# A change to a kernel

A Trainium2 kernel in Tile for eight cores. Each change is traced through the code before it is run; then its result is given, and at the end why.

## The inputs

From the reference program:

~~~python
D_MODEL = 1024
BATCH = 1
SEQ = 512
DEPTH = 2
N_EVEN = (DEPTH + 1) // 2
N_ODD = DEPTH // 2
EPS = 1e-6
N_MOD = 6
ATTN_WIDTH = D_MODEL // 2
HEAD_DIM = 64
N_HEADS = ATTN_WIDTH // HEAD_DIM
Q_PER_KV = 4
N_KV_HEADS = N_HEADS // Q_PER_KV
KV_WIDTH = N_KV_HEADS * HEAD_DIM
WINDOW = 128
BLOCK = 128
CONV_WIDTH = D_MODEL - ATTN_WIDTH
CONV_K = 3
IN_WIDTH = ATTN_WIDTH + 2 * KV_WIDTH + 3 * CONV_WIDTH
SPLITS = (ATTN_WIDTH,
          ATTN_WIDTH + KV_WIDTH,
          ATTN_WIDTH + 2 * KV_WIDTH,
          ATTN_WIDTH + 2 * KV_WIDTH + CONV_WIDTH,
          ATTN_WIDTH + 2 * KV_WIDTH + 2 * CONV_WIDTH)
MIX_OUT_WIDTH = ATTN_WIDTH + CONV_WIDTH
POOL_SIZES = (2, 4, 8, 16)
N_POOL_GROUPS = len(POOL_SIZES)
POOL_GROUP = D_MODEL // N_POOL_GROUPS
N_EXPERTS = 16
N_EXPERT_GROUPS = 4
EXPERTS_PER_GROUP = N_EXPERTS // N_EXPERT_GROUPS
TOP_K = 2
EXPERT_FF = 256
kernel_name = "hybrid_swa_conv_pool_grouped_moe_adaln"
_drawn_inputs = setup_float32
def setup_float32(seed: int = 0) -> dict:
    key = jax.random.key(0)
    ks = jax.random.split(key, 20)
    f32 = jnp.float32
    nrm = lambda k, shape, sc: jax.random.normal(k, shape, f32) * sc
    return {
        "x": nrm(ks[0], (BATCH, SEQ, D_MODEL), 1.0),
        "c": nrm(ks[1], (BATCH, D_MODEL), 1.0),
        "w_ada": nrm(ks[2], (DEPTH, D_MODEL, N_MOD * D_MODEL), 0.5 * D_MODEL ** -0.5),
        "b_ada": nrm(ks[3], (DEPTH, N_MOD * D_MODEL), 0.02),
        "norm_mix": 1.0 + nrm(ks[4], (DEPTH, D_MODEL), 0.05),
        "norm_ffn": 1.0 + nrm(ks[5], (DEPTH, D_MODEL), 0.05),
        "w_in": nrm(ks[6], (N_EVEN, D_MODEL, IN_WIDTH), D_MODEL ** -0.5),
        "w_out": nrm(ks[7], (N_EVEN, MIX_OUT_WIDTH, D_MODEL), MIX_OUT_WIDTH ** -0.5),
        "sinks": nrm(ks[8], (N_EVEN, N_HEADS), 0.5),
        "conv_w": nrm(ks[9], (N_EVEN, CONV_K, CONV_WIDTH), CONV_K ** -0.5),
        "w_pool": nrm(ks[10], (N_ODD, N_POOL_GROUPS, POOL_GROUP, POOL_GROUP), POOL_GROUP ** -0.5),
        "pool_scale": 1.0 + nrm(ks[11], (N_ODD, D_MODEL), 0.1),
        "w_router": nrm(ks[12], (D_MODEL, N_EXPERTS), D_MODEL ** -0.5),
        "b_router": nrm(ks[13], (N_EXPERTS,), 0.01),
        "w_gate": nrm(ks[14], (DEPTH, N_EXPERTS, D_MODEL, EXPERT_FF), D_MODEL ** -0.5),
        "w_up": nrm(ks[15], (DEPTH, N_EXPERTS, D_MODEL, EXPERT_FF), D_MODEL ** -0.5),
        "w_down": nrm(ks[16], (DEPTH, N_EXPERTS, EXPERT_FF, D_MODEL), EXPERT_FF ** -0.5),
        "norm_final": 1.0 + nrm(ks[17], (D_MODEL,), 0.05),
    }
def setup_float32(seed=0):
    import zlib
    import numpy as np
    out = dict(_drawn_inputs(seed))
    spreads = {}
    factors = {'sinks': 3.131}
    for name, (base, spread) in spreads.items():
        noise = np.random.default_rng([zlib.crc32(name.encode()), seed]).standard_normal(out[name].shape)
        drawn = base * np.exp(spread * noise) if base else spread * noise
        out[name] = __import__('jax').numpy.asarray(drawn.astype(out[name].dtype))
    for name, factor in factors.items():
        out[name] = (out[name] * factor).astype(out[name].dtype)
    return out
def setup_inputs():
    return {k: jnp.asarray(v).astype(jnp.bfloat16) for k, v in setup_float32(0).items()}
~~~

## The kernel

This version passes the check below. Parts that the changes do not touch are left out, as marked.

~~~python
from contextlib import ExitStack
import ml_dtypes
import numpy as np
import concourse.bass as bass
from concourse import mybir
BF = mybir.dt.bfloat16
F32 = mybir.dt.float32
I32 = mybir.dt.int32
U32 = mybir.dt.uint32
ALU = mybir.AluOpType
ACTF = mybir.ActivationFunctionType
X = mybir.AxisListType.X
GROUPS = [list(range(8))]
ALL8 = ("core_a", "core_b", "hbm")
EPS = 1e-6
NEG = -1.0e30
CAP = 32
SHARED = {"wada0": "s_wada", "wada1": "s_wada", "x": "s_x", "ysend": "s_x", "uT": "s_ut", "htok": "s_ut", "ht2": "s_ut",
          "hid": "s_hid", "cu": "s_cu", "xh": "s_cu", "h2": "s_cgs", "h3": "s_h3x", "hn": "s_hn", "win": "s_win", "wins": "s_wins", "junk0": "s_wins", "junk1": "s_hid", "gb": "s_gb",
          "h1": "s_h1", "h4": "s_h1", "xoT": "s_h3x", "h1sq": "s_sq", "h2sq": "s_sq", "h3sq": "s_sq",
          "h1b": "s_hb", "h2b": "s_hb", "h3b": "s_hb", "cgs": "s_cgs"}
def _order(tc, a, b, sync):
    cls = mybir.DependencyClass.Sync if sync else mybir.DependencyClass.NoSync
    tc.add_manual_dep(a.ins, b.ins.name, mybir.DependencyInfo(cls, mybir.DependencyReason.DATA), reason="order")
class _InOrder:
    def __init__(self, tc, engine):
        self.tc, self.engine, self.last = tc, engine, None
    def __getattr__(self, name):
        call = getattr(self.engine, name)
        def run(*args, **kw):
            inst = call(*args, **kw)
            if self.last is not None:
                _order(self.tc, inst, self.last, False)
            self.last = inst
            return inst
        return run
def input_shard_spec():
    return {
        "c": (None, ALL8),
        "w_ada": (None, ALL8, None),
        "w_gate": (None, ALL8, None, None),
        "w_up": (None, ALL8, None, None),
        "w_down": (None, ALL8, None, None),
    }
def _tables():
# ... lines 46 to 51 left out
    slot = (np.arange(4)[:, None] * 64 + np.arange(32)[None, :]).astype(np.float64)
    t["iotap"] = np.tile(slot.reshape(-1), (128, 1))
    p2 = np.zeros((2, 4, 2, 16))
    for b in range(2):
        p2[b] = slot[:, None, 16 * b:16 * b + 16]
    t["iotap2"] = np.tile(p2.reshape(-1), (128, 1))
    t["iota4"] = np.tile(np.arange(4), (128, 1))
    t["iota64"] = np.tile(np.arange(4) * 64, (128, 1))
# ... lines 60 to 63 left out
    t["mlt"] = np.tile(mlt.reshape(-1), (128, 1))
# ... lines 65 to 74 left out
def _attn_bias():
    i = np.arange(128)[:, None]
    j = np.arange(256)[None, :]
    dist = i + 128 - j
    ok = (dist >= 0) & (dist < 128)
    out = np.zeros((8, 128, 256), np.float32)
    for h in range(8):
        out[h] = np.where(ok, dist * 2.0 ** (-(h + 1.0)), -NEG)
    return out.reshape(8 * 128, 256)
# ... lines 84 to 99 left out
def kernel(tc, ins, outs):
    nc = tc.nc
    G, SP = nc.gpsimd, nc.sync
    T, V, S = _InOrder(tc, nc.tensor), _InOrder(tc, nc.vector), _InOrder(tc, nc.scalar)
    GO = _InOrder(tc, nc.gpsimd)
    out = outs[0]
    with tc.sbuf_pool(name="sb", bufs=1) as sb, tc.sbuf_pool(name="wk", bufs=2) as wk, \
            tc.psum_pool(name="pb", bufs=5) as pb, tc.psum_pool(name="pm", bufs=3) as pm, ExitStack() as stack:
        uid = [0]
        def st(shape, dt, name):
            uid[0] += 1
            tag = SHARED.get(name, "%s_%d" % (name, uid[0]))
            return sb.tile(shape, dt, name="%s_%d" % (name, uid[0]), tag=tag)
        def big(shape, dt=F32):
            return pb.tile(shape, dt, name="big", tag="big")
        def small(shape, dt=F32):
            return pm.tile(shape, dt, name="small", tag="small")
        def after(a, b, sync=True):
            _order(tc, a, b, sync)
        queue = []
        def load(depth=3, gate=None, **kw):
            d = SP.dma_start(**kw)
            if queue:
                after(d, queue[-1], sync=False)
            if depth and len(queue) >= depth:
                after(d, queue[-depth])
            if gate is not None:
                after(d, gate)
            if depth:
                queue.append(d)
            return d
        ada_in = [st([128, 8, n], F32, "adaall") for n in (16, 32, 48)]
# ... lines 132 to 139 left out
        free_sems = list(cc.sems)
        def send(dst, src, **pattern):
            sem = free_sems.pop(0)
            inc = cc.remote_dma_broadcast_einops(dst, src, remote_sem=sem, **pattern)
            cc.wait_inc(sem, inc, acquire=[dst])
# ... lines 145 to 149 left out
        S.dma_start(out=c_sb[:], in_=ins["c"][0, :].rearrange("(p o) -> p o", o=1))
        S.dma_start(out=ident_t[:], in_=ctab_d[:, 0:128])
        x_sb = st([128, 4, 1024], BF, "x")
        wada0 = st([128, 6144], BF, "wada0")
        def ldx(i):
            load(20, out=x_sb[:, i, :], in_=ins["x"][0, i * 128:(i + 1) * 128, :])
        def ldada0(i, **kw):
            load(out=wada0[:, i * 1024:(i + 1) * 1024], in_=ins["w_ada"][0, :, i * 1024:(i + 1) * 1024], **kw)
# ... lines 158 to 163 left out
        onesc = onesc_t[:]
        cu = st([128, 514], BF, "cu")
        V.memset(cu[:], 0.0)
        convw = st([128, 3], BF, "convw")
        V.memset(convw[:], 0.0)
        gs8s, gpays = [], []
        for l in range(2):
            g8 = st([64, 8], F32, "gs8")
            V.memset(g8[:], NEG)
            gs8s.append(g8)
            gp_ = st([16, 8, CAP], BF, "gpay")
            V.memset(gp_[:], 0.0)
            gpays.append(gp_)
        ldx(0)
        ldx(1)
        ldada0(0, depth=20)
        ldada0(1, depth=20)
        pid = SP.partition_id()
        kvh = SP.snap(pid // 4)
        ldx(2)
        ldx(3)
        rowsA = st([96, 128], BF, "rowsA")
        G.dma_start(out=rowsA[:], in_=ins["b_ada"][:, :].rearrange("l (r p) -> (l r) p", p=128))
        rowsB = st([48, 128], BF, "rowsB")
        for k, nm in enumerate(("norm_mix", "norm_ffn")):
            G.dma_start(out=rowsB[k * 16:(k + 1) * 16, :], in_=ins[nm][:, :].rearrange("l (r p) -> (l r) p", p=128))
        G.dma_start(out=rowsB[32:40, :], in_=ins["norm_final"][:].rearrange("(r p) -> r p", p=128))
        G.dma_start(out=rowsB[40:48, :], in_=ins["pool_scale"][0, :].rearrange("(r p) -> r p", p=128))
        win = st([128, 8, 3, 128], BF, "win")
        w_in = ins["w_in"][0]
        def ldwin(m, lo, o):
            load(20, out=win[:, :, m, lo:lo + 64], in_=w_in[:, bass.ds(o, 64)].rearrange("(k p) c -> p k c", p=128))
        ldwin(0, 0, pid * 64)
        ldwin(1, 0, kvh * 64 + 512)
        ldwin(0, 64, pid * 64 + 768)
        ldwin(1, 64, pid * 64 + 1280)
        ldwin(2, 0, kvh * 64 + 640)
        ldwin(2, 64, pid * 64 + 1792)
        bias_d = nc.inline_tensor(_attn_bias(), name="abias")
        abias = st([128, 256], F32, "abias")
        load(0, out=abias[:], in_=bias_d[bass.ds(pid * 128, 128), :])
        sink = st([128, 1], BF, "sink")
        load(0, out=sink[:], in_=ins["sinks"][0:1, bass.ds(pid, 1)].partition_broadcast(128).rearrange("p a b -> p (a b)"))
        load(0, out=convw[64:128, :], in_=ins["conv_w"][0][:, bass.ds(pid * 64, 64)].rearrange("k c -> c k"),
             allow_slow_non_contiguous=True)
        for i in range(2, 6):
            ldada0(i)
        load(0, out=cb[:], in_=ctab_d[:, 128:])
        xo = st([64, 1024], BF, "xo")
        load(0, out=xo[:], in_=ins["x"][0][bass.ds(pid * 64, 64), :])
        wr_b = st([128, 8, 16], BF, "wr_b")
        load(0, out=wr_b[:], in_=ins["w_router"][:, :].rearrange("(k p) e -> p k e", p=128))
        br_b = st([64, 16], BF, "br_b")
        load(0, out=br_b[:], in_=ins["b_router"][:].partition_broadcast(64))
        wout = st([128, 8, 1024], BF, "wout")
        for r in range(0, 8, 2):
            for k in range(2):
                load(4, out=wout[k * 64:(k + 1) * 64, r:r + 2, :],
                     in_=ins["w_out"][0, k * 512 + r * 64:k * 512 + (r + 2) * 64, :].rearrange("(r p) c -> p r c", p=64))
        wg = st([128, 2, 2, 8, 256], BF, "wg")
        wu = st([128, 2, 2, 8, 256], BF, "wu")
        wd = st([128, 2, 2, 2, 1024], BF, "wd")
        def ldup(l, gate=None):
            for k in range(0, 8, 4):
                for e in range(2):
                    load(out=wg[:, l, e, k:k + 4], gate=gate,
                         in_=ins["w_gate"][l, e, k * 128:(k + 4) * 128, :].rearrange("(k p) f -> p k f", p=128))
                    gate = None
                    load(out=wu[:, l, e, k:k + 4], in_=ins["w_up"][l, e, k * 128:(k + 4) * 128, :].rearrange("(k p) f -> p k f", p=128))
        def lddown(l, gate=None):
            for e in range(2):
                for f in range(2):
                    load(out=wd[:, l, e, f], gate=gate, in_=ins["w_down"][l, e, f * 128:(f + 1) * 128, :])
                    gate = None
        def cbs(k, p=128):
            return cb[0:p, off[k][0] - 128:off[k][1] - 128]
        ident = ident_t[:]
        dummy = st([128, 1], F32, "dummy")
        S.activation(out=dummy[:], in_=zer[:, 0:1], func=ACTF.Tanh)
        def warm(n, w=512):
            ps = small([128, 512])
            for _ in range(n):
                T.matmul(ps[:, 0:w], lhsT=zer[:, 0:128], rhs=zer[:, 0:w], start=True, stop=True)
        def rsqrt(dst, mean, on_pool=False):
            p = dst.shape[0]
            t = wk.tile([p, 1], F32, name="rs_t")
            (GO if on_pool else V).tensor_scalar(out=t[:], in0=mean, scalar1=EPS, scalar2=None, op0=ALU.add)
            GO.tensor_tensor(out=dst, in0=t[:], in1=mhalf[0:p, :], op=ALU.pow)
        cth = st([128, 1], F32, "cth")
        S.activation(out=cth[:], in_=c_sb[:], func=ACTF.Tanh, scale=0.5)
        cnd = st([128, 1], F32, "cnd")
        V.tensor_scalar(out=cnd[:], in0=cth[:], scalar1=0.5, scalar2=0.5, op0=ALU.mult, op1=ALU.add)
        cnd2 = st([128, 1], F32, "cnd2")
        V.tensor_tensor(out=cnd2[:], in0=cnd[:], in1=c_sb[:], op=ALU.mult)
        chl = st([128, 2], BF, "chl")
        V.tensor_copy(chl[:, 0:1], cnd2[:])
        V.tensor_tensor(out=chl[:, 1:2], in0=cnd2[:], in1=chl[:, 0:1], op=ALU.subtract)
# ... lines 261 to 263 left out
        gam = st([128, 48], F32, "gam")
        def ada_part(k, l, w, c0, c1):
            n = c1 - c0
            ps = small([128, n, 2])
            for i in range(n):
                T.matmul(ps[:, i, :], lhsT=w[:, (c0 + i) * 128:(c0 + i + 1) * 128], rhs=chl[:], start=True, stop=True)
            part = st([128, n], F32, "adap")
            V.tensor_reduce(out=part[:], in_=ps[:], axis=X, op=ALU.add)
            return part
        def ada_join(k, l, c0, c1):
            msl = mod[:, l * 48 + c0:l * 48 + c1]
            V.tensor_reduce(out=msl, in_=ada_in[k][:].rearrange("p r n -> p n r"), axis=X, op=ALU.add)
            V.tensor_tensor(out=msl, in0=msl, in1=badaT[:, l * 48 + c0:l * 48 + c1], op=ALU.add)
        def md(l, j):
            return mod[:, l * 48 + j * 8:l * 48 + j * 8 + 8]
        def scale_of(l, j, gcol, name):
            t = st([128, 8], F32, name)
            V.scalar_tensor_tensor(out=t[:], in0=md(l, j), scalar=1.0, in1=gam[:, gcol:gcol + 8], op0=ALU.add, op1=ALU.mult)
            return t
# ... lines 283 to 286 left out
        def moments(i):
            q = wk.tile([128, 2], F32, name="half_ss")
            if i < 3:
                if i % 2 == 0:
                    junk = st([128, 1024], BF, "junk0")
                    S.activation(out=junk[:], in_=x_sb[:, i, :], func=ACTF.Square, scale=1.0 / 32, accum_out=ss0[:, i:i + 1])
                else:
                    junk = st([128, 1024], BF, "junk1")
                    V.tensor_tensor_reduce(out=junk[:], in0=x_sb[:, i, :], in1=x_sb[:, i, :], scale=1.0 / 1024, scalar=0.0,
                                           op0=ALU.mult, op1=ALU.add, accum_out=ss0[:, i:i + 1])
            else:
                junk = st([128, 1024], BF, "junk0")
                S.activation(out=junk[:, 0:512], in_=x_sb[:, i, 0:512], func=ACTF.Square, scale=1.0 / 32, accum_out=q[:, 0:1])
                junk = st([128, 1024], BF, "junk1")
                V.tensor_tensor_reduce(out=junk[:, 512:], in0=x_sb[:, i, 512:], in1=x_sb[:, i, 512:], scale=1.0 / 1024, scalar=0.0,
                                       op0=ALU.mult, op1=ALU.add, accum_out=q[:, 1:2])
                GO.tensor_tensor(out=ss0[:, i:i + 1], in0=q[:, 0:1], in1=q[:, 1:2], op=ALU.add)
            rsqrt(rstd0[:, i:i + 1], ss0[:, i:i + 1], on_pool=True)
        def xtile(i):
            V.tensor_scalar(out=diag[:, i, :], in0=ident, scalar1=rstd0[:, i:i + 1], scalar2=None, op0=ALU.mult)
            pss = []
            for hf in range(2):
                ps = big([128, 4, 128])
                for k in range(4):
                    dt = hf * 4 + k
                    T.matmul(ps[:, k, :], lhsT=x_sb[:, i, dt * 128:(dt + 1) * 128], rhs=diag[:, i, :], start=True, stop=True)
                pss.append(ps)
            return pss
        def xput(i, pss):
            for hf in range(2):
                o = uT[:, hf * 4:hf * 4 + 4, i * 128:(i + 1) * 128]
                (V.tensor_copy(o, pss[hf][:]) if hf else S.copy(out=o, in_=pss[hf][:]))
        moments(0)
        moments(1)
        p0 = xtile(0)
        p1 = xtile(1)
        moments(2)
        xput(0, p0)
        part0 = ada_part(0, 0, wada0, 0, 16)
        send(ada_in[0][:], part0[:], repeat="R p f -> S p R f")
        xput(1, p1)
        tpa = small([128, 96], BF)
        T.transpose(tpa[:], rowsA[:], ident[0:96, 0:96])
        tpb = small([128, 48], BF)
        T.transpose(tpb[:], rowsB[:], ident[0:48, 0:48])
        moments(3)
        p2 = xtile(2)
        xput(2, p2)
        V.tensor_copy(badaT[:], tpa[:])
        V.tensor_copy(gam[:], tpb[:])
        p3 = xtile(3)
        warm(5)
        ada_join(0, 0, 0, 16)
        a1_0 = scale_of(0, 1, 0, "a1_0")
        b1b = st([128, 8], BF, "b1b")
        V.tensor_copy(b1b[:], md(0, 0))
        xput(3, p3)
        wins = st([128, 8, 3, 128], BF, "wins")
        for dt in range(8):
            if dt % 2 == 0:
                V.tensor_scalar(out=wins[:, dt], in0=win[:, dt], scalar1=a1_0[:, dt:dt + 1], scalar2=None, op0=ALU.mult)
            else:
                S.activation(out=wins[:, dt], in_=win[:, dt], func=ACTF.Copy, scale=a1_0[:, dt:dt + 1])
        pbp = small([128, 3])
        for m in range(3):
            for dt in range(8):
                T.matmul(pbp[:, m:m + 1], lhsT=win[:, dt, m, :], rhs=b1b[:, dt:dt + 1], start=(dt == 0), stop=(dt == 7))
        pbs = st([128, 3], F32, "pbs")
        V.tensor_copy(pbs[:], pbp[:])
        nqb = st([128, 1], F32, "nqb")
        V.tensor_scalar(out=nqb[:], in0=pbp[:, 0:1], scalar1=-0.125, scalar2=None, op0=ALU.mult)
# ... lines 358 to 366 left out
        wr_f = st([128, 8, 16], F32, "wr_f")
# ... lines 368 to 385 left out
        rden = st([128, 4], F32, "rden")
        def project(hh, m):
            c0, c1 = hh * 256, hh * 256 + 256
            ps = big([128, 256])
            for dt in range(8):
                T.matmul(ps[:], lhsT=wins[:, dt, m, :], rhs=uT[:, dt, c0:c1], start=(dt == 0), stop=(dt == 7))
            if m == 0:
                S.activation(out=qT[:, c0:c1], in_=ps[0:64, :], func=ACTF.Identity, scale=-0.125, bias=nqb[0:64, :])
                S.activation(out=bgs[64:128, c0:c1], in_=ps[64:128, :], func=ACTF.Identity, bias=pbs[64:128, 0:1])
            elif m == 1:
                V.tensor_scalar(out=kT[:, c0:c1], in0=ps[0:64, :], scalar1=pbs[0:64, 1:2], scalar2=None, op0=ALU.add)
                S.activation(out=cgs[64:128, c0:c1], in_=ps[64:128, :], func=ACTF.Identity, bias=pbs[64:128, 1:2])
            else:
                S.activation(out=vT[:, c0:c1], in_=ps[0:64, :], func=ACTF.Identity, bias=pbs[0:64, 2:3])
                V.scalar_tensor_tensor(out=cu[64:128, 2 + c0:2 + c1], in0=ps[64:128, :], scalar=pbs[64:128, 2:3],
                                       in1=cgs[64:128, c0:c1], op0=ALU.add, op1=ALU.mult)
        def conv_out(hh):
            c0, c1 = hh * 256, hh * 256 + 256
            ps = big([128, 256])
            for k in range(3):
                T.matmul(ps[:], lhsT=diagc[:, k, :], rhs=cu[:, c0 + k:c1 + k], start=(k == 0), stop=(k == 2))
            V.tensor_tensor(out=catT[64:128, c0:c1], in0=ps[64:128, :], in1=bgs[64:128, c0:c1], op=ALU.mult)
        prob = {}
        def scores(b):
            k0 = 0 if b else 128
            ps = big([128, 256])
            T.matmul(ps[:, k0:], lhsT=qT[:, b * 128:(b + 1) * 128], rhs=kT[:, (b - 1) * 128 + k0:(b + 1) * 128],
                     start=True, stop=True)
            s = wk.tile([128, 256], F32, name="score")
            V.tensor_tensor_reduce(out=s[:, k0:], in0=ps[:, k0:], in1=abias[:, k0:], scale=1.0, scalar=nsink[:, 0:1],
                                   op0=ALU.add, op1=ALU.min, accum_out=nmx[:, b:b + 1])
            p = st([128, 256], BF, "prob")
            S.activation(out=p[:, k0:], in_=s[:, k0:], func=ACTF.Exp, scale=-1.0, bias=nmx[:, b:b + 1],
                         accum_out=sm[:, b:b + 1])
            prob[b] = p
        def values(hh):
            sl = slice(2 * hh, 2 * hh + 2)
            psv = small([128, 2, 64], BF)
            for i, b in enumerate((2 * hh, 2 * hh + 1)):
                T.transpose(psv[:, i, :], vT[:, b * 128:(b + 1) * 128], ident[0:64, 0:64])
            S.copy(out=vtok[:, sl, :], in_=psv[:])
        def normalise(hh):
            sl = slice(2 * hh, 2 * hh + 2)
            S.activation(out=es[:, sl], in_=nmx[:, sl], func=ACTF.Exp, bias=sink_f[:, 0:1])
            V.tensor_tensor(out=den[:, sl], in0=sm[:, sl], in1=es[:, sl], op=ALU.add)
            V.reciprocal(out=rden[:, sl], in_=den[:, sl])
            for b in (2 * hh, 2 * hh + 1):
                k0 = 0 if b else 128
                pn = st([128, 256], BF, "pn")
                V.tensor_scalar(out=pn[:, k0:], in0=prob[b][:, k0:], scalar1=rden[:, b:b + 1], scalar2=None, op0=ALU.mult)
                prob[b] = pn
        def weigh(hh):
            for b in (2 * hh, 2 * hh + 1):
                k0 = 0 if b else 128
                pn = prob[b]
                pt = small([128, 256], BF)
                if b:
                    T.transpose(pt[:, 0:128], pn[:, 0:128], ident)
                T.transpose(pt[:, 128:256], pn[:, 128:256], ident)
                pT = wk.tile([128, 256], BF, name="pT")
                (V.tensor_copy(pT[:, k0:], pt[:, k0:]) if b % 2 else S.copy(out=pT[:, k0:], in_=pt[:, k0:]))
                prob[b] = pT
            for b in (2 * hh, 2 * hh + 1):
                pT = prob[b]
                ov = small([64, 128])
                if b:
                    T.matmul(ov[:], lhsT=vtok[:, b - 1, :], rhs=pT[:, 0:128], start=True, stop=False)
                T.matmul(ov[:], lhsT=vtok[:, b, :], rhs=pT[:, 128:256], start=(b == 0), stop=True)
                (S.copy(out=catT[0:64, b * 128:(b + 1) * 128], in_=ov[:]) if b % 2 else
                 V.tensor_copy(catT[0:64, b * 128:(b + 1) * 128], ov[:]))
        project(0, 0)
        project(0, 1)
        project(0, 2)
        scores(0)
        scores(1)
        project(1, 0)
        values(0)
        project(1, 1)
        normalise(0)
        project(1, 2)
        scores(2)
        scores(3)
        part1 = ada_part(1, 0, wada0, 16, 48)
        send(ada_in[1][:], part1[:], repeat="R p f -> S p R f")
        weigh(0)
        values(1)
        conv_out(0)
        normalise(1)
        conv_out(1)
        weigh(1)
        send(cat[:], catT[:].rearrange("p (s t) -> p s t", s=8), rearrange="R p S f -> S p R f")
        ada_join(1, 0, 16, 48)
        def moe_consts(l):
            a2 = scale_of(l, 4, 16 + 8 * l, "a2")
            w = st([128, 8, 16], F32, "wrp")
            GO.tensor_tensor(out=w[:], in0=wr_f[:], in1=a2[:].unsqueeze(2).to_broadcast([128, 8, 16]), op=ALU.mult)
            mc[l] = [a2, w, None]
        def moe_bias(l):
            ps = small([64, 16])
            for dt in range(8):
                T.matmul(ps[:], lhsT=md(l, 3)[:, dt:dt + 1].to_broadcast([128, 64]), rhs=wr_f[:, dt, :], start=(dt == 0), stop=(dt == 7))
            k = st([64, 16], F32, "cst")
            V.tensor_copy(k[:], ps[:])
            mc[l][2] = k
        mc = {}
        moe_consts(0)
        xoT = st([128, 8, 64], F32, "xoT")
        for hf in range(2):
            ps = small([128, 4, 64], BF)
            for k in range(4):
                dt = hf * 4 + k
                T.transpose(ps[:, k, :], xo[:, dt * 128:(dt + 1) * 128], ident[0:64, 0:64])
            S.copy(out=xoT[:, hf * 4:hf * 4 + 4, :], in_=ps[:])
        moe_bias(0)
        def residual(ps2, base, gcol, name, cast=True):
            h = st([128, 8, 64], F32, name)
            sq = st([128, 8, 64] if cast else [128, 8, 2, 64], BF, name + "sq")
            hb = st([128, 8, 64], BF, name + "b") if cast else None
            for hf in range(2):
                hv = h[:, hf * 4:hf * 4 + 4, :]
                t = wk.tile([128, 4, 64], F32, name="res_t")
                V.tensor_tensor(out=t[:], in0=ps2[hf][:], in1=gcol[:, hf * 4:hf * 4 + 4].unsqueeze(2).to_broadcast([128, 4, 64]), op=ALU.mult)
                V.tensor_tensor(out=hv, in0=t[:], in1=base[:, hf * 4:hf * 4 + 4, :], op=ALU.add)
                hs = h[:, hf * 4:hf * 4 + 4, :]
                S.activation(out=sq[:, hf * 4:hf * 4 + 4], in_=hs if cast else hs.unsqueeze(2).to_broadcast([128, 4, 2, 64]),
                             func=ACTF.Square, scale=1.0 / 32)
            if cast:
                for hf in range(2):
                    S.copy(out=hb[:, hf * 4:hf * 4 + 4, :], in_=h[:, hf * 4:hf * 4 + 4, :])
            return h, sq, hb
        def token_rstd(sq, name):
            ps = small([64, 1])
            for dt in range(8):
                T.matmul(ps[:], lhsT=sq[:, dt, :], rhs=onesc, start=(dt == 0), stop=(dt == 7))
            r = st([64, 1], F32, name + "r")
            rsqrt(r[:], ps[:])
            return r
        def to_tokens(hb):
            ps = small([64, 8, 128], BF)
            for dt in range(8):
                T.transpose(ps[:, dt, :], hb[:, dt, :], ident)
            return ps
        def moe(l, h, sq, hb, side, mid, tail, n_warm):
            a2, wrp, cst = mc[l]
            raw = small([64, 16])
            msq = small([64, 1])
            for hf in range(2):
                for dt in range(hf * 4, hf * 4 + 4):
                    T.matmul(raw[:], lhsT=h[:, dt, :], rhs=wrp[:, dt, :], start=(dt == 0), stop=(dt == 7))
                for dt in range(hf * 4, hf * 4 + 4):
                    T.matmul(msq[:], lhsT=sq[:, dt, :], rhs=onesc, start=(dt == 0), stop=(dt == 7))
            rstd = st([64, 1], F32, "rstd")
            rsqrt(rstd[:], msq[:])
            lg = st([64, 16], F32, "lg")
            V.scalar_tensor_tensor(out=lg[:], in0=raw[:], scalar=rstd[:, 0:1], in1=cst[:], op0=ALU.mult, op1=ALU.add)
            th = st([64, 16], F32, "th")
            th_i = S.activation(out=th[:], in_=lg[:], func=ACTF.Tanh, scale=0.5)
            htok = st([64, 1024], BF, "htok")
            pst = to_tokens(hb)
            after(S.copy(out=htok[:], in_=pst[:].rearrange("p a b -> p (a b)")), th_i, sync=False)
            bi = st([64, 16], F32, "bi")
            V.scalar_tensor_tensor(out=bi[:], in0=th[:], scalar=0.5, in1=br_h[:], op0=ALU.mult, op1=ALU.add)
            b3 = bi[:].rearrange("p (g j) -> p g j", g=4)
            bi_i = b3.unsqueeze(2).to_broadcast([64, 4, 4, 4])
            bi_j = b3.unsqueeze(3).to_broadcast([64, 4, 4, 4])
            pair = st([64, 4, 16], F32, "pair")
            V.tensor_tensor(out=pair[:].rearrange("p g (j i) -> p g j i", j=4), in0=bi_i, in1=bi_j, op=ALU.add)
            gs8 = gs8s[l]
            offd = pair[:, :, 1:16].rearrange("p g (a b) -> p g a b", a=3)[:, :, :, 0:4]
            V.tensor_reduce(out=gs8[:, 0:4], in_=offd, axis=mybir.AxisListType.XY, op=ALU.max)
            mx8 = st([64, 8], F32, "mx8")
# ... lines 557 to 559 left out
            oh = st([64, 4], BF, "oh")
            V.tensor_tensor(out=oh[:], in0=cbs("iota4", 64), in1=ix8[:, 0:1].to_broadcast([64, 4]), op=ALU.is_equal)
            cum = small([64, 4])
            T.matmul(cum[:], lhsT=cbs("ones", 1), rhs=cbs("iota64", 1), start=True, stop=False)
            T.matmul(cum[:], lhsT=cbs("upper", 64), rhs=oh[:], start=False, stop=True)
            slot = st([64, 1], F32, "slot")
            sj = st([64, 4], F32, "sj")
            V.tensor_tensor_reduce(out=sj[:], in0=cum[:], in1=oh[:], scale=1.0, scalar=0.0, op0=ALU.mult, op1=ALU.add,
                                   accum_out=slot[:])
            Pr = st([64, 128], BF, "Pr")
            V.tensor_scalar(out=Pr[:], in0=cbs("iotap", 64), scalar1=slot[:, 0:1], scalar2=rstd[:, 0:1],
                            op0=ALU.is_equal, op1=ALU.mult)
            xss = []
            for hf in range(2):
                xs = big([128, 4, 128])
                for k in range(4):
                    dt = hf * 4 + k
                    T.matmul(xs[:, k, :], lhsT=htok[:, dt * 128:(dt + 1) * 128], rhs=Pr[:], start=True, stop=True)
                xss.append(xs)
            side()
            for hf in range(2):
                xs = xss[hf]
                py = wk.tile([128, 8, 4, CAP], BF, name="pay")
                for k in range(4):
                    dt = hf * 4 + k
                    o = py[:, :, k, :].rearrange("p (g h) s -> p g h s", g=4)
                    i_ = xs[:, k, :].rearrange("p (g s) -> p g s", g=4).unsqueeze(2).to_broadcast([128, 4, 2, 32])
                    if k % 2 == 0:
                        last = V.tensor_scalar(out=o, in0=i_, scalar1=a2[:, dt:dt + 1], scalar2=md(l, 3)[:, dt:dt + 1],
                                        op0=ALU.mult, op1=ALU.add)
                    else:
                        S.activation(out=o, in_=i_, func=ACTF.Identity, scale=a2[:, dt:dt + 1],
                                     bias=md(l, 3)[:, dt:dt + 1])
                send(rcv[l][hf][:].rearrange("p r n s -> p r (n s)"), py[:].rearrange("p r n s -> p r (n s)"),
                     rearrange="R p S f -> S p R f")
            gt = st([64, 4, 4, 4], F32, "gt")
            ge = st([64, 4, 4, 4], F32, "ge")
            V.tensor_tensor(out=gt[:], in0=bi_i, in1=bi_j, op=ALU.is_gt)
            V.tensor_tensor(out=ge[:], in0=bi_i, in1=bi_j, op=ALU.is_ge)
            P = st([64, 128], BF, "P")
# ... lines 600 to 604 left out
            rank = st([64, 16], F32, "rank")
            V.tensor_reduce(out=rank[:].rearrange("p (g j) -> p g j", g=4), in_=gt[:], axis=X, op=ALU.add)
            scs = st([64, 16], F32, "scs")
            GO.tensor_scalar(out=scs[:], in0=th[:], scalar1=0.5, scalar2=0.5, op0=ALU.mult, op1=ALU.add)
            gsel = st([64, 16], F32, "gsel")
            V.scalar_tensor_tensor(out=gsel[:], in0=rank[:], scalar=2.0, in1=scs[:], op0=ALU.is_lt, op1=ALU.mult)
            gsg = st([64, 4, 4], F32, "gsg")
            V.tensor_tensor(out=gsg[:], in0=gsel[:].rearrange("p (g j) -> p g j", g=4),
                            in1=oh[:].unsqueeze(2).to_broadcast([64, 4, 4]), op=ALU.mult)
            g4 = st([64, 4], F32, "g4")
            V.tensor_reduce(out=g4[:], in_=gsg[:].rearrange("p g j -> p j g"), axis=X, op=ALU.add)
# ... lines 616 to 623 left out
            def up(hf, ef):
                e, f = ef // 2, ef % 2
                for q, w in enumerate((wg, wu)):
                    for k in range(4):
                        dt = hf * 4 + k
                        mm = T.matmul(hps[ef][:, q, :], lhsT=w[:, l, e, dt, f * 128:(f + 1) * 128], rhs=rcv[l][hf][:, :, k, :],
                                      start=(dt == 0 and q == 0), stop=(dt == 7 and q == 1))
                return mm
# ... lines 632 to 641 left out
            PT = st([128, 2, 64], BF, "PT")
# ... lines 643 to 654 left out
            for ef in range(4):
# ... lines 656 to 658 left out
                tg = wk.tile([128, 256], F32, name="tg")
                S.activation(out=tg[:], in_=ps[:, 0, :], func=ACTF.Tanh, scale=0.5)
                bb = wk.tile([128, 256], BF, name="bb")
                V.tensor_tensor(out=bb[:], in0=ps[:, 1, :], in1=gb[:, ef // 2, :], op=ALU.mult)
                aa = wk.tile([128, 256], BF, name="aa")
# ... lines 664 to 691 left out
        for hf in range(2):
            ps = big([128, 4, 64])
            for k in range(4):
                dt = hf * 4 + k
                for r in range(8):
                    mm = T.matmul(ps[:, k, :], lhsT=wout[:, r, dt * 128:(dt + 1) * 128], rhs=cat[:, r, :],
                                  start=(r == 0), stop=(r == 7))
                    first = first or mm
            mixps.append(ps)
        ldup(0, first)
        wada1 = st([128, 6144], BF, "wada1")
        for i in range(6):
            load(out=wada1[:, i * 1024:(i + 1) * 1024], in_=ins["w_ada"][1, :, i * 1024:(i + 1) * 1024])
        wpool = st([128, 8, 256], BF, "wpool")
        pool_d = nc.inline_tensor(_pool_tables(), name="ptab")
        ptab = st([128, 2, 4, 64], BF, "ptab")
        def later_loads(gate):
            lddown(0, gate)
            for i in range(2):
                load(out=wpool[:, i * 4:i * 4 + 4], in_=ins["w_pool"][0, i * 2:i * 2 + 2].rearrange("g (c p) e -> p (g c) e", p=128))
            load(0, out=ptab[:].rearrange("p a g t -> p (a g t)"), in_=pool_d[bass.ds(pid * 128, 128), :])
            ldup(1)
            lddown(1)
        def layer1_ada():
            part = ada_part(2, 1, wada1, 0, 48)
            send(ada_in[2][:], part[:], repeat="R p f -> S p R f")
        h1, sq1, hb1 = residual(mixps, xoT, md(0, 2), "h1")
        h2, sq2, hb2 = residual(moe(0, h1, sq1, hb1, lambda: None, later_loads, layer1_ada, 26), h1, md(0, 5), "h2")
        ada_join(2, 1, 0, 48)
        moe_consts(1)
        a1_1 = scale_of(1, 1, 8, "a1_1")
        psg = st([128, 8], F32, "psg")
        V.tensor_tensor(out=psg[:], in0=gam[:, 40:48], in1=md(1, 2), op=ALU.mult)
        rs1 = token_rstd(sq2, "p1")
        pst2 = to_tokens(hb2)
        xh = st([64, 1024], BF, "xh")
        pv = pst2[:].rearrange("p a b -> p (a b)")
        V.tensor_scalar(out=xh[32:64, 0:512], in0=pv[32:64, 0:512], scalar1=rs1[32:64, 0:1], scalar2=None, op0=ALU.mult)
        S.activation(out=xh[32:64, 512:1024], in_=pv[32:64, 512:1024], func=ACTF.Copy, scale=rs1[32:64, 0:1])
        ht2 = st([64, 1024], BF, "ht2")
        S.copy(out=ht2[:, 0:512], in_=pv[:, 0:512])
        V.tensor_copy(ht2[:, 512:1024], pv[:, 512:1024])
        send(xhalo[:], xh[48:64, :], repeat="R p f -> S (R p) f")
        Mr = st([64, 256], BF, "Mr")
        V.tensor_scalar(out=Mr[:], in0=ptab[0:64, 0].rearrange("p g t -> p (g t)"), scalar1=rs1[:, 0:1], scalar2=None, op0=ALU.mult)
        pooled = st([128, 8, 64], BF, "pooled")
        pps = [big([128, 4, 64]) for _ in range(2)]
        for dt in range(8):
            g = dt // 2
            T.matmul(pps[dt // 4][:, dt % 4, :], lhsT=ht2[:, dt * 128:(dt + 1) * 128], rhs=Mr[:, g * 64:(g + 1) * 64],
                     start=(dt % 4 == 0), stop=False)
        warm(12, 128)
        for dt in range(8):
            g = dt // 2
            T.matmul(pps[dt // 4][:, dt % 4, :], lhsT=xhalo[:, dt * 128:(dt + 1) * 128], rhs=ptab[:, 1, g, :], start=False,
                     stop=(dt % 4 == 3))
        for hf in range(2):
            V.tensor_tensor(out=pooled[:, hf * 4:hf * 4 + 4, :], in0=pps[hf][:],
                            in1=a1_1[:, hf * 4:hf * 4 + 4].unsqueeze(2).to_broadcast([128, 4, 64]), op=ALU.mult)
        plps = []
        for hf in range(2):
            ps = big([128, 4, 64])
            for k in range(4):
                dt = hf * 4 + k
                g = dt // 2
                for cc_ in range(2):
                    T.matmul(ps[:, k, :], lhsT=wpool[:, 2 * g + cc_, (dt % 2) * 128:(dt % 2 + 1) * 128], rhs=pooled[:, 2 * g + cc_, :],
                             start=(cc_ == 0), stop=(cc_ == 1))
            plps.append(ps)
        moe_bias(1)
        h3, sq3, hb3 = residual(plps, h2, psg, "h3")
        h4, sq4, hb4 = residual(moe(1, h3, sq3, hb3, lambda: None, lambda start: None, lambda: None, 28), h3, md(1, 5), "h4", cast=False)
        rps = small([128, 1])
        for dt in range(8):
            T.matmul(rps[:], lhsT=sq4[:, dt].rearrange("p c t -> p (c t)"), rhs=onesc, start=(dt == 0), stop=(dt == 7))
        rsf = st([128, 1], F32, "rsf")
        rsqrt(rsf[:], rps[:])
        hn = st([128, 4, 2, 64], F32, "hn")
        V.tensor_tensor(out=hn[:].rearrange("p k c t -> p c k t"), in0=h4[:].rearrange("p (c k) t -> p c k t", c=2),
                        in1=gam[:, 32:40].rearrange("p (c k) -> p c k", c=2).unsqueeze(3).to_broadcast([128, 2, 4, 64]), op=ALU.mult)
        for q in range(2):
            ps = big([128, 2, 128])
            for k in range(2):
                T.transpose(ps[:, k, :], hn[:, q * 2 + k].rearrange("p c t -> p (c t)"), identf[:])
            o = st([128, 256], BF, "otk")
            i_ = ps[:].rearrange("p a b -> p (a b)")
            if q == 0:
                V.tensor_scalar(out=o[:], in0=i_, scalar1=rsf[:, 0:1], scalar2=None, op0=ALU.mult)
            else:
                S.activation(out=o[:], in_=i_, func=ACTF.Copy, scale=rsf[:, 0:1])
            send(oall[q][:], o[:], repeat="R p f -> S p R f")
        for q in range(2):
            for c in range(2):
# ... lines 785 to 788 left out
~~~

## The check

Each version is built for the chip and then run in the instruction-level simulator with its race detector on. The run must end, and the outputs must be finite and agree with the reference within bounds. A version can fail by a data race, a semaphore race, a deadlock, NaN or inf, wrong values, a read of memory that it has not written, or a refusal by the build. The simulator fills memory that was never written with NaN and refuses most reads of bytes that still belong to an earlier tile. Tile gives a tile its slot at its first write; tiles of one tag take their slots in the order in which the code first writes them, while other ready work may be reordered; a deadlock over slots is found when the kernel is built.

## Change 1, to the kernel above

~~~diff
--- before.py
+++ after.py
@@ -16,7 +16,7 @@
 NEG = -1.0e30
 CAP = 32
 SHARED = {"wada0": "s_wada", "wada1": "s_wada", "x": "s_x", "ysend": "s_x", "uT": "s_ut", "htok": "s_ut", "ht2": "s_ut",
-          "hid": "s_hid", "cu": "s_cu", "xh": "s_cu", "h2": "s_cgs", "h3": "s_h3x", "hn": "s_hn", "win": "s_win", "wins": "s_wins", "junk0": "s_wins", "junk1": "s_hid", "gb": "s_gb",
+          "hid": "s_hid", "cu": "s_cu", "xh": "s_cu", "h2": "s_cgs", "h3": "s_h3x", "hn": "s_hn", "win": "s_win", "wins": "s_wins", "junk0": "s_h1", "junk1": "s_hid", "gb": "s_gb",
           "h1": "s_h1", "h4": "s_h1", "xoT": "s_h3x", "h1sq": "s_sq", "h2sq": "s_sq", "h3sq": "s_sq",
           "h1b": "s_hb", "h2b": "s_hb", "h3b": "s_hb", "cgs": "s_cgs"}
 def _order(tc, a, b, sync):
@@ -180,8 +180,6 @@
         ldada0(1, depth=20)
         pid = SP.partition_id()
         kvh = SP.snap(pid // 4)
-        ldx(2)
-        ldx(3)
         rowsA = st([96, 128], BF, "rowsA")
         G.dma_start(out=rowsA[:], in_=ins["b_ada"][:, :].rearrange("l (r p) -> (l r) p", p=128))
         rowsB = st([48, 128], BF, "rowsB")
@@ -199,6 +197,8 @@
         ldwin(1, 64, pid * 64 + 1280)
         ldwin(2, 0, kvh * 64 + 640)
         ldwin(2, 64, pid * 64 + 1792)
+        ldx(2)
+        ldx(3)
         bias_d = nc.inline_tensor(_attn_bias(), name="abias")
         abias = st([128, 256], F32, "abias")
         load(0, out=abias[:], in_=bias_d[bass.ds(pid * 128, 128), :])
@@ -320,7 +320,6 @@
         moments(1)
         p0 = xtile(0)
         p1 = xtile(1)
-        moments(2)
         xput(0, p0)
         part0 = ada_part(0, 0, wada0, 0, 16)
         send(ada_in[0][:], part0[:], repeat="R p f -> S p R f")
@@ -329,18 +328,13 @@
         T.transpose(tpa[:], rowsA[:], ident[0:96, 0:96])
         tpb = small([128, 48], BF)
         T.transpose(tpb[:], rowsB[:], ident[0:48, 0:48])
-        moments(3)
-        p2 = xtile(2)
-        xput(2, p2)
         V.tensor_copy(badaT[:], tpa[:])
         V.tensor_copy(gam[:], tpb[:])
-        p3 = xtile(3)
         warm(5)
         ada_join(0, 0, 0, 16)
         a1_0 = scale_of(0, 1, 0, "a1_0")
         b1b = st([128, 8], BF, "b1b")
         V.tensor_copy(b1b[:], md(0, 0))
-        xput(3, p3)
         wins = st([128, 8, 3, 128], BF, "wins")
         for dt in range(8):
             if dt % 2 == 0:
@@ -434,7 +428,7 @@
                 pn = st([128, 256], BF, "pn")
                 V.tensor_scalar(out=pn[:, k0:], in0=prob[b][:, k0:], scalar1=rden[:, b:b + 1], scalar2=None, op0=ALU.mult)
                 prob[b] = pn
-        def weigh(hh):
+        def weigh_in(hh):
             for b in (2 * hh, 2 * hh + 1):
                 k0 = 0 if b else 128
                 pn = prob[b]
@@ -445,6 +439,7 @@
                 pT = wk.tile([128, 256], BF, name="pT")
                 (V.tensor_copy(pT[:, k0:], pt[:, k0:]) if b % 2 else S.copy(out=pT[:, k0:], in_=pt[:, k0:]))
                 prob[b] = pT
+        def weigh_out(hh):
             for b in (2 * hh, 2 * hh + 1):
                 pT = prob[b]
                 ov = small([64, 128])
@@ -458,32 +453,45 @@
         project(0, 2)
         scores(0)
         scores(1)
+        moments(2)
+        moments(3)
+        normalise(0)
+        p2 = xtile(2)
+        values(0)
+        xput(2, p2)
+        p3 = xtile(3)
+        xput(3, p3)
+        part1 = ada_part(1, 0, wada0, 16, 48)
+        send(ada_in[1][:], part1[:], repeat="R p f -> S p R f")
+        weigh_in(0)
         project(1, 0)
-        values(0)
         project(1, 1)
-        normalise(0)
+        weigh_out(0)
+        conv_out(0)
         project(1, 2)
         scores(2)
         scores(3)
-        part1 = ada_part(1, 0, wada0, 16, 48)
-        send(ada_in[1][:], part1[:], repeat="R p f -> S p R f")
-        weigh(0)
+        ada_join(1, 0, 16, 48)
         values(1)
-        conv_out(0)
         normalise(1)
         conv_out(1)
-        weigh(1)
+        weigh_in(1)
+        weigh_out(1)
         send(cat[:], catT[:].rearrange("p (s t) -> p s t", s=8), rearrange="R p S f -> S p R f")
-        ada_join(1, 0, 16, 48)
         def moe_consts(l):
             a2 = scale_of(l, 4, 16 + 8 * l, "a2")
             w = st([128, 8, 16], F32, "wrp")
             GO.tensor_tensor(out=w[:], in0=wr_f[:], in1=a2[:].unsqueeze(2).to_broadcast([128, 8, 16]), op=ALU.mult)
             mc[l] = [a2, w, None]
         def moe_bias(l):
+            b2 = st([128, 8, 2], BF, "b2hl")
+            V.tensor_copy(b2[:, :, 0], md(l, 3))
+            V.tensor_tensor(out=b2[:, :, 1], in0=md(l, 3), in1=b2[:, :, 0], op=ALU.subtract)
             ps = small([64, 16])
             for dt in range(8):
-                T.matmul(ps[:], lhsT=md(l, 3)[:, dt:dt + 1].to_broadcast([128, 64]), rhs=wr_f[:, dt, :], start=(dt == 0), stop=(dt == 7))
+                for j in range(2):
+                    T.matmul(ps[:], lhsT=b2[:, dt, j:j + 1].to_broadcast([128, 64]), rhs=wr_b[:, dt, :],
+                             start=(dt == 0 and j == 0), stop=(dt == 7 and j == 1))
             k = st([64, 16], F32, "cst")
             V.tensor_copy(k[:], ps[:])
             mc[l][2] = k
@@ -497,6 +505,7 @@
                 T.transpose(ps[:, k, :], xo[:, dt * 128:(dt + 1) * 128], ident[0:64, 0:64])
             S.copy(out=xoT[:, hf * 4:hf * 4 + 4, :], in_=ps[:])
         moe_bias(0)
+        warm(3)
         def residual(ps2, base, gcol, name, cast=True):
             h = st([128, 8, 64], F32, name)
             sq = st([128, 8, 64] if cast else [128, 8, 2, 64], BF, name + "sq")
@@ -521,11 +530,14 @@
             rsqrt(r[:], ps[:])
             return r
         def to_tokens(hb):
-            ps = small([64, 8, 128], BF)
-            for dt in range(8):
-                T.transpose(ps[:, dt, :], hb[:, dt, :], ident)
-            return ps
-        def moe(l, h, sq, hb, side, mid, tail, n_warm):
+            pair = []
+            for hf in range(2):
+                ps = small([64, 4, 128], BF)
+                for k in range(4):
+                    T.transpose(ps[:, k, :], hb[:, hf * 4 + k, :], ident)
+                pair.append(ps)
+            return pair
+        def moe(l, h, sq, hb, mid, tail, n_warm):
             a2, wrp, cst = mc[l]
             raw = small([64, 16])
             msq = small([64, 1])
@@ -542,7 +554,9 @@
             th_i = S.activation(out=th[:], in_=lg[:], func=ACTF.Tanh, scale=0.5)
             htok = st([64, 1024], BF, "htok")
             pst = to_tokens(hb)
-            after(S.copy(out=htok[:], in_=pst[:].rearrange("p a b -> p (a b)")), th_i, sync=False)
+            S.copy(out=htok[:, 0:512], in_=pst[0][:].rearrange("p a b -> p (a b)"))
+            S.copy(out=htok[:, 512:1024], in_=pst[1][:].rearrange("p a b -> p (a b)"))
+            warm(14, 128)
             bi = st([64, 16], F32, "bi")
             V.scalar_tensor_tensor(out=bi[:], in0=th[:], scalar=0.5, in1=br_h[:], op0=ALU.mult, op1=ALU.add)
             b3 = bi[:].rearrange("p (g j) -> p g j", g=4)
@@ -569,27 +583,31 @@
             Pr = st([64, 128], BF, "Pr")
             V.tensor_scalar(out=Pr[:], in0=cbs("iotap", 64), scalar1=slot[:, 0:1], scalar2=rstd[:, 0:1],
                             op0=ALU.is_equal, op1=ALU.mult)
+            warm(5, 128)
+            mine = []
             xss = []
-            for hf in range(2):
-                xs = big([128, 4, 128])
-                for k in range(4):
-                    dt = hf * 4 + k
+            for q in range(4):
+                xs = big([128, 2, 128])
+                for k in range(2):
+                    dt = q * 2 + k
                     T.matmul(xs[:, k, :], lhsT=htok[:, dt * 128:(dt + 1) * 128], rhs=Pr[:], start=True, stop=True)
                 xss.append(xs)
-            side()
             for hf in range(2):
-                xs = xss[hf]
                 py = wk.tile([128, 8, 4, CAP], BF, name="pay")
-                for k in range(4):
+                for k in (0, 2, 1, 3):
                     dt = hf * 4 + k
                     o = py[:, :, k, :].rearrange("p (g h) s -> p g h s", g=4)
-                    i_ = xs[:, k, :].rearrange("p (g s) -> p g s", g=4).unsqueeze(2).to_broadcast([128, 4, 2, 32])
-                    if k % 2 == 0:
+                    i_ = xss[dt // 2][:, k % 2, :].rearrange("p (g s) -> p g s", g=4).unsqueeze(2).to_broadcast([128, 4, 2, 32])
+                    if k < 2:
                         last = V.tensor_scalar(out=o, in0=i_, scalar1=a2[:, dt:dt + 1], scalar2=md(l, 3)[:, dt:dt + 1],
-                                        op0=ALU.mult, op1=ALU.add)
+                                               op0=ALU.mult, op1=ALU.add)
+                        mine.append(last)
                     else:
-                        S.activation(out=o, in_=i_, func=ACTF.Identity, scale=a2[:, dt:dt + 1],
-                                     bias=md(l, 3)[:, dt:dt + 1])
+                        act = S.activation(out=o, in_=i_, func=ACTF.Identity, scale=a2[:, dt:dt + 1],
+                                           bias=md(l, 3)[:, dt:dt + 1])
+                        for v in mine[-2:]:
+                            tc.declare_no_dep(act.ins, v.ins, reason="other columns of the payload")
+                            tc.declare_no_dep(v.ins, act.ins, reason="other columns of the payload")
                 send(rcv[l][hf][:].rearrange("p r n s -> p r (n s)"), py[:].rearrange("p r n s -> p r (n s)"),
                      rearrange="R p S f -> S p R f")
             gt = st([64, 4, 4, 4], F32, "gt")
@@ -716,7 +734,7 @@
             part = ada_part(2, 1, wada1, 0, 48)
             send(ada_in[2][:], part[:], repeat="R p f -> S p R f")
         h1, sq1, hb1 = residual(mixps, xoT, md(0, 2), "h1")
-        h2, sq2, hb2 = residual(moe(0, h1, sq1, hb1, lambda: None, later_loads, layer1_ada, 26), h1, md(0, 5), "h2")
+        h2, sq2, hb2 = residual(moe(0, h1, sq1, hb1, later_loads, layer1_ada, 30), h1, md(0, 5), "h2")
         ada_join(2, 1, 0, 48)
         moe_consts(1)
         a1_1 = scale_of(1, 1, 8, "a1_1")
@@ -725,12 +743,13 @@
         rs1 = token_rstd(sq2, "p1")
         pst2 = to_tokens(hb2)
         xh = st([64, 1024], BF, "xh")
-        pv = pst2[:].rearrange("p a b -> p (a b)")
-        V.tensor_scalar(out=xh[32:64, 0:512], in0=pv[32:64, 0:512], scalar1=rs1[32:64, 0:1], scalar2=None, op0=ALU.mult)
-        S.activation(out=xh[32:64, 512:1024], in_=pv[32:64, 512:1024], func=ACTF.Copy, scale=rs1[32:64, 0:1])
+        pv = [p[:].rearrange("p a b -> p (a b)") for p in pst2]
         ht2 = st([64, 1024], BF, "ht2")
-        S.copy(out=ht2[:, 0:512], in_=pv[:, 0:512])
-        V.tensor_copy(ht2[:, 512:1024], pv[:, 512:1024])
+        V.tensor_scalar(out=xh[32:64, 0:512], in0=pv[0][32:64], scalar1=rs1[32:64, 0:1], scalar2=None, op0=ALU.mult)
+        S.activation(out=xh[32:64, 512:1024], in_=pv[1][32:64], func=ACTF.Copy, scale=rs1[32:64, 0:1])
+        V.tensor_copy(ht2[:, 0:512], pv[0])
+        S.copy(out=ht2[:, 512:1024], in_=pv[1])
+        warm(14, 128)
         send(xhalo[:], xh[48:64, :], repeat="R p f -> S (R p) f")
         Mr = st([64, 256], BF, "Mr")
         V.tensor_scalar(out=Mr[:], in0=ptab[0:64, 0].rearrange("p g t -> p (g t)"), scalar1=rs1[:, 0:1], scalar2=None, op0=ALU.mult)
@@ -740,7 +759,7 @@
             g = dt // 2
             T.matmul(pps[dt // 4][:, dt % 4, :], lhsT=ht2[:, dt * 128:(dt + 1) * 128], rhs=Mr[:, g * 64:(g + 1) * 64],
                      start=(dt % 4 == 0), stop=False)
-        warm(12, 128)
+        moe_bias(1)
         for dt in range(8):
             g = dt // 2
             T.matmul(pps[dt // 4][:, dt % 4, :], lhsT=xhalo[:, dt * 128:(dt + 1) * 128], rhs=ptab[:, 1, g, :], start=False,
@@ -758,21 +777,27 @@
                     T.matmul(ps[:, k, :], lhsT=wpool[:, 2 * g + cc_, (dt % 2) * 128:(dt % 2 + 1) * 128], rhs=pooled[:, 2 * g + cc_, :],
                              start=(cc_ == 0), stop=(cc_ == 1))
             plps.append(ps)
-        moe_bias(1)
         h3, sq3, hb3 = residual(plps, h2, psg, "h3")
-        h4, sq4, hb4 = residual(moe(1, h3, sq3, hb3, lambda: None, lambda start: None, lambda: None, 28), h3, md(1, 5), "h4", cast=False)
+        h4, sq4, hb4 = residual(moe(1, h3, sq3, hb3, lambda start: None, lambda: None, 30), h3, md(1, 5), "h4", cast=False)
+        hn = st([128, 4, 2, 64], F32, "hn")
+        for q in range(2):
+            V.tensor_tensor(out=hn[:, q * 2:q * 2 + 2].rearrange("p k c t -> p c k t"),
+                            in0=h4[:].rearrange("p (c k) t -> p c k t", c=2)[:, :, q * 2:q * 2 + 2],
+                            in1=gam[:, 32:40].rearrange("p (c k) -> p c k", c=2)[:, :, q * 2:q * 2 + 2].unsqueeze(3).to_broadcast([128, 2, 2, 64]),
+                            op=ALU.mult)
         rps = small([128, 1])
         for dt in range(8):
             T.matmul(rps[:], lhsT=sq4[:, dt].rearrange("p c t -> p (c t)"), rhs=onesc, start=(dt == 0), stop=(dt == 7))
         rsf = st([128, 1], F32, "rsf")
         rsqrt(rsf[:], rps[:])
-        hn = st([128, 4, 2, 64], F32, "hn")
-        V.tensor_tensor(out=hn[:].rearrange("p k c t -> p c k t"), in0=h4[:].rearrange("p (c k) t -> p c k t", c=2),
-                        in1=gam[:, 32:40].rearrange("p (c k) -> p c k", c=2).unsqueeze(3).to_broadcast([128, 2, 4, 64]), op=ALU.mult)
+        tps = []
         for q in range(2):
             ps = big([128, 2, 128])
             for k in range(2):
                 T.transpose(ps[:, k, :], hn[:, q * 2 + k].rearrange("p c t -> p (c t)"), identf[:])
+            tps.append(ps)
+        for q in range(2):
+            ps = tps[q]
             o = st([128, 256], BF, "otk")
             i_ = ps[:].rearrange("p a b -> p (a b)")
             if q == 0:
~~~

### Trace

1. The hunks, in order.
   - `junk0` moves from tag `s_wins` to `s_h1`.
   - `ldx(2)` and `ldx(3)` move behind the `ldwin` loads.
   - `moments`, `xtile` and `xput` of tiles 2 and 3 move behind `scores(1)`.
   - `weigh` splits into `weigh_in` and `weigh_out`; `conv_out(0)`, `part1` and `ada_join(1, ...)` move earlier.
   - `moe_bias` uses bf16 high and low parts (`b2hl`) with `wr_b`; a `warm(3)` is added.
   - `to_tokens` gives two `small` tiles; `htok` takes two copies.
   - `moe` loses `side`, gains warms, uses four `big` tiles for `xss`, and calls `declare_no_dep` on payload writers.
   - The pool part reads two banks; `moe_bias(1)` moves between its two matmul groups.
   - `hn` is built earlier in halves; the final transposes run before the scaling.

2. Tag `s_h1`. `junk0` is 1024 bf16, 2048 bytes; `h1` is 8*64 fp32, also 2048 bytes. First writes come as junk0(0), junk0(2), junk0(3), `h1`, `h4`, which is code order. Under the old tag, `wins` would lie between junk0(0) and junk0(2) and still be read by `project(1, ...)`; the new tag removes that. `junk1` keeps `s_hid`: junk1(1) and junk1(3) precede `hid`. No inversion.

3. Load queue. Depth-20 loads number 2 `ldx`, 2 `ldada0`, 6 `ldwin` and 2 `ldx`, 12 in all, below 20. `ldada0(2)` then waits on `queue[-3]`, the last `ldwin`. `xtile(2)` reads `x_sb[:, 2]`, written by `ldx(2)`, a tracked write. Closed.

4. Does `project(0, m)` read unwritten `uT`? It reads columns 0 to 255, written by `xput(0)` and `xput(1)`. `project(1, m)` reads 256 to 511, after `xput(2)` and `xput(3)`. `ysend`, sharing `s_x`, comes later, in the expert phase. `conv_out(0)` now runs before `project(1, 2)`: for k=2 it reads `cu[:, 2:258]`, so column 257 is the last, and `project(0, 2)` wrote 2 to 257 over a zeroed tile. Written in time.

5. Attention tiles. `weigh_in(0)` makes pT for b=0 and b=1, filling both `wk` slots; `weigh_out(0)` reads them before `weigh_in(1)` writes two more. `scores(2)` and `scores(3)` set only `prob[2]` and `prob[3]` in between. For b=0 only `pT[:, 128:256]` is written and read. `vtok` blocks 0 and 1 come from `values(0)`, 2 and 3 from `values(1)`.

6. Could the five `big` slots lock here? Three projections and two scores take a to e. `xtile(2)` takes a and b, whose readers are in `project`; `xtile(3)` takes c and d; `project(1, 0)` takes e, released by the score reduction. `project(1, 1)` takes a again, read by `xput(2)`. Each releasing reader is earlier in its engine's order and needs nothing later. On VectorE the `moments(3)` reduction precedes `normalise(0)`, then diag(2), which waits for GpSimd's rstd; GpSimd waits only for both half sums. No cycle.

7. Sends. Semaphores come from `free_sems.pop(0)`. The order stays ada0, ada1, cat, two payloads and so on, equal on every core. The early `ada_join(1, 0, 16, 48)` waits for data each core sends before its own join, so no core waits on something behind its own wait.

8. Router constant. `wr_b` is loaded once, has its own tag and is bf16 like `b2`. `start` holds only at dt=0, j=0, `stop` at dt=7, j=1: 16 matmuls in one group. Low plus high leaves a relative error near 2^-17, a few 1e-6 in a logit. The lines forming `wr_f` are left out; its product with `a2` as router weights agrees with it being the plain weights. `moe_bias(1)` follows `moe_consts(1)`, so `mc[1]` exists.

9. Does that group disturb `pps`? The Trainium skill's PSUM page states that a first matmul clears written-bits over its own 2 KiB bank and the quadrants it writes. `moe_bias` uses a `small` bank, while `pps` holds two `big` ones, so the open sums keep their bits. The pool `small` slots run rstd, pst2[0], pst2[1], warm in the first, bias in the second; pst2[0] is released by the VectorE reads of `xh` and `ht2`, before bias work. Closed.

10. `small` slots in `moe`: raw 0, msq 1, pst0 2, pst1 1 after the rsqrt read, warm 0 after `lg`, then `cum` and the second warm in slots freed by then. All readers precede. Four `xss` banks follow two `mixps` banks: c, d, e, then a, released by `residual`. Later expert tiles reuse banks that the payload operations release; those lines are partly left out, but the releasing reads precede them.

11. Do the undeclared orders race? k=0,1 go to VectorE and read `xss[2*hf]`; k=2,3 go to ScalarE and read `xss[2*hf+1]`. For hf=1, k=0 gives dt=4, tile 2; k=3 gives dt=7, tile 3. The banks differ, so the same-bank collision that the Trainium skill's PSUM page describes cannot arise. In `py` each k owns a 64-byte run per r, disjoint from the others. For hf=1, k=2, `mine[-2:]` also names hf=0's k=1, which wrote the other `pay` slot. Nothing overlapping loses an edge.

12. Slot reuse of `pay` in layer 1: the VectorE first write takes the released slot, while the ScalarE write no longer follows it. Can it run before layer 0's send has read? It needs `xss`, hence layer 1's router, hence expert results that all cores computed from those very payloads and sent back. The order holds through data. Whether `send` still waits on all four writers rests on the builder's tracking; the edges removed are only writer against writer.

13. Halo and tail. VectorE reads `pv[0]` only and ScalarE `pv[1]` only; `xh` rows 32 to 63 are written before 48 to 63 are sent. `hn` halves cover k=0,1 and 2,3 with shapes [128,2,2,64] on all operands, both before the transposes; two `big` banks hold `tps`. `rsf` is formed before scaling. Nothing is unwritten.

14. No place yielded a fault. The riskiest access is ScalarE's payload write beside VectorE's under `declare_no_dep`; `i_ = xss[dt // 2][:, k % 2, :]` with `if k < 2` separates banks, and the k columns separate bytes. The forecast is a pass, with residual doubt about a race on the payload.

Verdict before the run: it passes the check (chance of passing: 80 in 100).

### Result

The version passed the check.

## Why change 1 passed

A near version deadlocked:

~~~text
concourse.bass_interp.DeadlockException: Deadlock detected!
Tile junk0_86_417 (needed by I-418, InstActivation from kernel.py::31) is waiting for a slot of tag 's_wins' of pool 'sb' (bufs=1); all of that tag's slots are held by wins_61_303.
If the tiles on a line above must be live at the same time, raise bufs= for their tag or give some of them another tag.
Core 0, ins I-420, InstTensorScalarPtr from kernel.py::31 deadlocked waiting for instruction I-418, InstActivation from kernel.py::31 to complete in instruction I-420
Core 0, ins I-421, InstTensorTensor from kernel.py::31 deadlocked waiting for instruction I-420, InstTensorScalarPtr from kernel.py::31 to complete in instruction I-421
[cut]
~~~

From that version to this one:

~~~diff
--- before.py
+++ after.py
@@ -17,5 +17,5 @@
 CAP = 32
 SHARED = {"wada0": "s_wada", "wada1": "s_wada", "x": "s_x", "ysend": "s_x", "uT": "s_ut", "htok": "s_ut", "ht2": "s_ut",
-          "hid": "s_hid", "cu": "s_cu", "xh": "s_cu", "h2": "s_cgs", "h3": "s_h3x", "hn": "s_hn", "win": "s_win", "wins": "s_wins", "junk0": "s_wins", "junk1": "s_hid", "gb": "s_gb",
+          "hid": "s_hid", "cu": "s_cu", "xh": "s_cu", "h2": "s_cgs", "h3": "s_h3x", "hn": "s_hn", "win": "s_win", "wins": "s_wins", "junk0": "s_h1", "junk1": "s_hid", "gb": "s_gb",
           "h1": "s_h1", "h4": "s_h1", "xoT": "s_h3x", "h1sq": "s_sq", "h2sq": "s_sq", "h3sq": "s_sq",
           "h1b": "s_hb", "h2b": "s_hb", "h3b": "s_hb", "cgs": "s_cgs"}
~~~

Most fragile is the scratch tile of the squares. `moments(2)` and `moments(3)` now stand after `scores(1)`, so `junk0` is first written for tile 2 after `wins`. The rule, from the check above and the message: tiles of a tag take their slot at first write in code order, and `sb` has `bufs=1`.

With `"junk0": "s_wins"`, that Square needs the slot that `wins` holds. `wins` is freed only after the matmuls of `project(1, 0)` to `project(1, 2)`. These read `uT` columns 256 to 511, written by `xput(2)` and `xput(3)`, which need `diag`, which needs `rstd0`, which needs that Square's `accum_out`. The cycle closes.

The near run prints it: `junk0_86_417`, needed by I-418, waits for `s_wins`, held by `wins_61_303`; I-420 waits for I-418 and I-421 for I-420. These are likely the Square of `moments(2)` and the add and pow of `rsqrt`.

`"junk0": "s_h1"` is the only line that differs. On that tag the order is three `junk0`, `h1`, `h4`; `junk0` has no reader, and `h1` and `h4` come only in `residual`. Both tiles take 2048 bytes. In the kernel before the change, `moments(2)` and `moments(3)` preceded `wins`, so `s_wins` was safe there.

On a chip. No chip run of this version is shown, and a pass in the simulator leaves that open.

The trace in hindsight. The forecast was right. Step 2 decided it: it saw that `wins` would lie between two `junk0` tiles and still be read by `project(1, ...)`. It did not carry the loop through `rstd0`, which makes it a deadlock.

Step 6 is false in "GpSimd waits only for both half sums". That holds for tile 3; for tile 2 GpSimd waits for one ScalarE Square over the whole row, `accum_out=ss0[:, i:i + 1]`, likely the wait of I-420 on I-418.

The pass settles in the simulator the payload doubt of steps 11, 12 and 14. Step 8 guessed at `wr_f`; steps 2, 4 and 10 leaned on left-out expert lines.

To carry over. When a move places a scratch tile's first write after another tile of the same one-slot tag, check whether that tile's remaining readers depend on the instruction that writes the scratch.
